# A change to a kernel

A Trainium2 kernel in raw Bass. Each change is traced through the code before it is run; then its result is given, and at the end why.

## The inputs

From the reference program:

~~~python
D_MODEL = 1024
BATCH = 1
SEQ = 512
DEPTH = 1
ROPE_THETA = 500000.0
EPS = 1e-6
Q_BLOCK = 128
A_HEADS = 8
A_KV_HEADS = 2
A_HEAD_DIM = 64
A_ROT_DIM = A_HEAD_DIM // 4
IDX_HEADS = 8
IDX_DIM = 64
IDX_ROT_DIM = IDX_DIM // 4
INDEX_TOPK_MAX = 256
B_HEADS = 8
B_Q_RANK = 256
B_KV_RANK = 128
B_NOPE_DIM = 64
B_ROPE_DIM = 32
B_V_DIM = 64
D_FF = 2816
CONV_WIDTH = 3
A_Q_W = A_HEADS * A_HEAD_DIM
A_KV_W = A_KV_HEADS * A_HEAD_DIM
IDX_Q_W = IDX_HEADS * IDX_DIM
B_OUT_W = B_HEADS * B_V_DIM
IN_SPLITS = [A_Q_W, A_KV_W, A_KV_W, IDX_Q_W, IDX_DIM, IDX_HEADS,
             B_Q_RANK, B_KV_RANK, B_ROPE_DIM, D_MODEL, D_MODEL]
IN_PROJ_W = int(sum(IN_SPLITS))
IN_OFFSETS = [int(o) for o in np.cumsum(IN_SPLITS)[:-1]]
N_META = 16
GRID_W = 64
HEAD_DIM = 64
BLOCK = 128
A_HEADS_2 = 4
NA_ROWS_MAX = 8
NA_COLS = 16
C_HEADS = 8
C_KV_HEADS = 2
WINDOW = 128
T5_BUCKETS = 32
T5_MAX_DIST = 128
N_BRANCH = 3
BRANCH_W = 512
A_COLS = 3 * A_HEADS_2 * 2 * HEAD_DIM
NEG = -1e30
def setup_inputs(seed=0):
    out = dict(first_inputs(seed))
    for name, value in second_inputs(seed + 1).items():
        if name != "x":
            out[name + "_2"] = value
    return out
def setup_inputs(seed=0):
    import zlib
    import numpy as np
    out = dict(_drawn_inputs(seed))
    spreads = {}
    factors = {'norm_mix_g': 3.638,
     'idx_k_norm_g': 4.987,
     'q_a_norm_g': 8.0,
     'kv_a_norm_g': 8.0,
     'norm_ffn_g': 3.201,
     'conv_b': 5.322,
     'lambda_q2_2': 4.402,
     'lambda_k2_2': 8.0,
     'subln_gain_2': 2.935,
     'sink_logits_2': 8.0,
     'norm_ffn2_2': 3.074}
    for name, (base, spread) in spreads.items():
        noise = np.random.default_rng([zlib.crc32(name.encode()), seed]).standard_normal(out[name].shape)
        drawn = base * np.exp(spread * noise) if base else spread * noise
        out[name] = __import__('jax').numpy.asarray(drawn.astype(out[name].dtype))
    for name, factor in factors.items():
        out[name] = (out[name] * factor).astype(out[name].dtype)
    return out
~~~

## The kernel

This version passes the check below. Parts that the changes do not touch are left out, as marked.

~~~python
from contextlib import ExitStack
import math
import numpy as np
import concourse.bass as bass
from concourse import mybir
P = 128
D = 1024
SEQ = 512
META = 16
T = META + SEQ
KT = D // P
D_FF = 2816
F_TILES = D_FF // P
HALF = F_TILES // 2
TOPK = min(256, SEQ // 4)
EPS = 1e-6
# ... lines 17 to 19 left out
LINE = 2 * T - 1
# ... lines 21 to 32 left out
AX = mybir.AxisListType
VECTORS = [("norm_mix_g", 8), ("norm_ffn_g", 8), ("norm_final_g", 8), ("norm_ffn1_2", 8), ("norm_mix_2", 8),
           ("norm_ffn2_2", 8), ("final_norm_2", 8), ("q_a_norm_g", 2), ("kv_a_norm_g", 1), ("subln_gain_2", 1),
           ("idx_k_norm_g", 1)]
GAIN = {}
for _name, _n in VECTORS:
    GAIN[_name] = sum(n for _, n in VECTORS[:len(GAIN)])
N_VEC = sum(n for _, n in VECTORS)
IN1 = dict(a_q=0, a_k=512, a_v=640, i_q=768, i_k=1280, b_cq=1352, b_ckv=1608, b_kr=1736, g_a=1768, g_b=2792)
IN2 = dict(A2q=0, A2k=512, A2v=1024, B2q=1536, B2k=2048, B2v=2560, C2q=3072)
TILES = [(0, META)] + [(META + P * j, P) for j in range(SEQ // P)]
# ... lines 44 to 55 left out
    def turn(period, rot, rows, first=0):
        m = np.zeros((P, P), np.float32)
        f = np.zeros((P, 1), np.float32)
        inv = (np.float32(THETA) ** (-np.arange(0, rot, 2, dtype=np.float32) / np.float32(rot))).astype(np.float32)
        for base in range(first, rows, period):
            for d in range(rot // 2):
                m[base + rot // 2 + d, base + d] = -1.0
                m[base + d, base + rot // 2 + d] = 1.0
                f[base + d] = f[base + rot // 2 + d] = inv[d]
        return m, f
    turn_a, freq_a = turn(64, 16, P)
    turn_b, freq_b = turn(96, 32, 96, first=64)
    square = np.concatenate([np.eye(P, dtype=np.float32), turn_a, turn_b, freq_a, freq_b,
                             columns.astype(np.float32)], axis=1)
    return square, onehot, band
# ... lines 71 to 92 stand in the diff
    return phase[0] == "proj_out" or (phase[0] == "down" and phase[2] == 1)
def norm_events(count, split, summed=False):
    e = {"table_in": 1, "sq_ready": 0 if summed else count, "sq_used": 1 if summed else count, "root_ready": 1,
# ... lines 96 to 102 left out
def share_tiles(items, numbers, places, apart=()):
    tiles = [(n, k) for n in numbers for k in range(items[n][3])]
    at, out = 0, []
# ... lines 106 to 118 left out
def work_of_front():
    items, order, turned = [], [], []
# ... lines 121 to 123 left out
    def dense(n, first=0, end=None):
# ... lines 125 to 197 left out
BRANCHES = ("A2", "B2", "C2")
# ... lines 199 to 203 left out
def work_of_mixers():
    items, order = [], []
# ... lines 206 to 261 left out
    for turn, (name, i) in enumerate(TURNS):
# ... lines 263 to 270 left out
        before = BRANCHES[BRANCHES.index(name) - 1] if name != "A2" else None
# ... lines 272 to 323 left out
def events(phase):
    kind = phase[0]
    if kind == "norm":
        count, _, split = NORMS[phase[1]]
        return 1, norm_events(count, split, phase[1] in SUMMED)
# ... lines 329 to 338 left out
        e.update(s_full=48, scored=units, negm=units, probs=units, rinv=units, o_full=48, o_out=48,
                 o_hi=16, normal=32, pt_full=len(FRONT_TURNED), pt_a=len(FRONT_TURNED), o_low=4, turned=ropes, roped=ropes, rope_step=ropes,
                 cos_done=ropes, y_done=KT, added=KT, topped=4)
        return 1, e
    if kind == "mixers":
# ... lines 344 to 346 left out
        e.update(s_full=count["pair"], meta_scored=32, scored=UNITS, negm=UNITS, probs=UNITS, lam_step=16, mixed=32,
                 pt_full=len(TURNED), pt_a=len(TURNED), meta_full=len(META_TURNED),
                 meta_out=len(META_TURNED), o_low=4, o_full=48, rinv=16 + 64, o_out=48, o_hi=32, normal=64,
                 sink_exp=32, sink_sum=32, squares_in=4, o_root=4, o_rstd=4, o_scaled=4, gate_ready=gates,
                 y_done=branches, added=16, bias_ok=32)
        e.update({f"bias_in{r}": bias_landed(max(b for b in range(80) if b % RING == r)) for r in range(RING)})
        return 1, e
# ... lines 354 to 366 stand in the diff
        self.engine, self.turn = engine, 0
    def enter(self, index):
        self.before, self.turn = {}, 0
        for ph in PHASES[:index]:
# ... lines 371 to 376 stand in the diff
    def loop(self, first, last, body):
        with self.engine.Fori(first, last) as turn:
            self.turn = turn
            body(turn)
        self.turn = 0
    def straight(self, turn, body):
        self.turn = turn
        body(turn)
        self.turn = 0
def item_tiles(phase):
    return (HALF, HALF) if phase[0] == "down" else (KT, KT)
def more_tiles(index):
    for ph in PHASES[index + 1:]:
        if ph[0] in ("prologue", "index", "front", "mixers", "proj_out", "up", "down"):
# ... lines 391 to 397 stand in the diff
            return ctx.enter_context(nc.sbuf_tensor(name, shape, dt))
        def flat(ap):
            return ap.rearrange("p a b -> p (a b)")
        h = sb("h", [P, KT, T])
        xn_hi = sb("xn_hi", [P, KT, T], F32R)
        xn_lo = sb("xn_lo", [P, KT, T], F32R)
        hid_hi = sb("hid_hi", [P, HALF, T], F32R)
        hid_lo = sb("hid_lo", [P, HALF, T], F32R)
        merged = sb("merged", [P, KT, T])
# ... lines 407 to 409 left out
        qbuf = sb("qbuf", [P, 2, T])
        kbuf = sb("kbuf", [P, 2, T])
        vT = sb("vT", [P, T])
# ... lines 413 to 416 left out
        bias = sb("bias", [P, 2, 5, T])
        aux = sb("aux", [P, 7 * SEQ + 32])
        cos_a, sin_a = aux[:, 0:SEQ], aux[:, SEQ:2 * SEQ]
# ... lines 420 to 426 stand in the diff
        stats = sb("stats", [P, 44])
        eye, turn_a, turn_b = const[:, 0:P], const[:, P:2 * P], const[0:96, 2 * P:2 * P + 96]
# ... lines 429 to 447 left out
        tmp = [pt[:, b, :, :].rearrange("p a b -> p (a b)")[:, 0:T] for b in range(2)]
        square_sum = vT[:, :]
        root, rstd = vT[:, :], flat(v_tok[:, :, :])[:, 0:T]
        causal = [bias[:, 1, 1 + j, META:T] for j in range(4)]
        ping, rope_x = bias[:, 0, 0, META:T], bias[:, 1, 0, META:T]
        front_probs = [probs[:, 0, 0:SEQ], probs[:, 1, 0:SEQ], aux[:, 4 * SEQ:5 * SEQ], aux[:, 5 * SEQ:6 * SEQ]]
        front_rows = aux[:, 6 * SEQ:7 * SEQ].rearrange("p (t d) -> p t d", t=4)
# ... lines 455 to 460 stand in the diff
        isc = [bias[:, 0, 1 + j, META:T] for j in range(4)]
        flat_bias = bias[:, :, :, :].rearrange("p a b c -> p (a b c)")
# ... lines 463 to 474 left out
        mx, negm, rowsum, rinv = small[:, 0:2], small[:, 2:4], small[:, 4:6], small[:, 6:8]
        neg_lam, lam = small[:, 10:11], small[:, 12:16]
# ... lines 477 to 483 stand in the diff
        sco = ctx.enter_context(nc.psum_tensor("sco", [P, 4, 512], F32))
        turned_of = [acc[:, 2, :], sco[:, 3, :]]
# ... lines 486 to 493 left out
        S = {name: ctx.enter_context(nc.semaphore(name)) for name in EVENTS}
# ... lines 495 to 500 left out
        dve_setup, out_turned, out_copied, bias_zero, rotary_in = (
            ctx.enter_context(nc.semaphore(s)) for s in
# ... lines 503 to 520 left out
        def span(ap, blk):
            return ap[:, META:T] if blk == 1 else ap.rearrange("p (s n) -> p s n", s=2)
        def banks(ps, first, blk, rows=slice(0, P)):
            return ps[rows, first, 0:SEQ] if blk == 1 else ps[rows, first:first + 2, 0:T // 2]
        def one(ap):
            return ap.rearrange("p a t -> p (a t)")
        def one_col(table3, row, f):
            return table3[:, row, bass.ds(f, 1)]
        def norm_of(name, blk):
# ... lines 530 to 532 left out
                return (lambda k: merged[:, k, :]), cq_hi, cq_lo
            if name == "kv_a_norm_g":
                return (lambda k: merged[:, 2, :]), ckv_hi, ckv_lo
# ... lines 536 to 541 stand in the diff
                return qbuf[0:96, at % 2, META:T], turn_b, cos_b, sin_b, 96
            return (queries_a[at] if kind == "aq" else kbuf[:, at, META:T]), turn_a, cos_a, sin_a, P
        def front_values(u):
# ... lines 545 to 688 left out
                    def turn(i):
                        rows(0, 1, w_out[ph[1]], i * (2 * P), KT)
                        rows(1, 1, w_out[ph[1]], i * (2 * P) + P, KT)
                    n.loop(0, 4, turn)
                elif kind == "up":
                    def turn(i):
                        rows(0, 1, w_up[ph[1]], i * P + ph[2] * HALF * P, KT)
                        rows(1, 1, w_up[ph[1]], i * P + (ph[2] * HALF * P + D_FF), KT)
                        if ph == ("up", 1, 0):
                            copy_row(lines_dram.ap(), line_dram.ap()[1], i, LINE, P)
# ... lines 699 to 703 left out
                    def turn(i):
                        rows(0, 1, w, i * (2 * P), HALF)
                        rows(1, 1, w, i * (2 * P) + P, HALF)
                        if ph == ("down", 1, 0):
                            for head in range(2):
                                copy_row(near_dram.ap(), line_dram.ap()[0, 4:12], i * 2 + head, NEAR, P)
                        elif ph in (("down", 1, 1), ("down", 2, 0)):
                            copy_row(grids_dram.ap(), rpb_dram.ap().rearrange("h r c -> h (r c)"), i + 4 * (ph[1] - 1),
                                     GRID, GRID_W)
# ... lines 713 to 716 left out
            sp.wait_ge(out_done, 64)
        @block.gpsimd
        def _(pool):
# ... lines 720 to 725 stand in the diff
            for s in range(2):
                pool.memset(raw[s][:, :, :], 0.0).then_inc(fills, 1)
            for index, ph in enumerate(PHASES):
                n.enter(index)
                if sums_squares(ph):
# ... lines 731 to 736 stand in the diff
                                ins = pool.tensor_copy(square_sum[:, c0:T], probs[:, s, c0:T])
                            else:
                                ins = pool.tensor_tensor(square_sum[:, c0:T], square_sum[:, c0:T], probs[:, s, c0:T],
                                                         ALU.add)
                            ins.then_inc(S["sq_added"], 1)
                    n.straight(0, lambda i: add(i, True))
                    n.loop(1, 4, add)
                if ph == ("front",):
                    for what, j, *part in FRONT_ORDER:
                        if what == "rope":
                            x, _, cos, _, rows = rope_of(j)
                            pool.wait_ge(S[f"acc_free{j % 2}"], n.at(f"acc_free{j % 2}", k_of_item(j)))
                            pool.wait_ge(S["roped"], n.at("roped", ROPES[j]))
                            pool.tensor_tensor(rope_x[0:rows, :], x, cos[0:rows, :], ALU.mult).then_inc(S["cos_done"], 1)
# ... lines 751 to 754 left out
                        elif what == "turn" and j >= 31 and j % 2 and j + 2 < FRONT_VALUES:
                            for u in (j + 1, j + 2):
                                pool.wait_ge(S["rinv"], n.at("rinv", u + 1))
                                pool.tensor_scalar(front_probs[u % 4], front_probs[u % 4], rinv8[:, u % 8:u % 8 + 1], None,
                                                   ALU.mult).then_inc(S["normal"], 1)
                if ph == ("mixers",):
                    mask = columns.rearrange("p (a c) -> p a c", a=1).to_broadcast([P, NA_ROWS, GRID_W])
                    sums = 0
                    for what, j, *part in ORDER:
# ... lines 764 to 771 left out
                        elif what == "dense" and ITEMS[j][0] == "branch" and part[1] == 4 and ITEMS[j][1] != "A2":
                            sums += 1
                            pool.wait_ge(S["y_done"], n.at("y_done", KT + sums))
                            total = merged[:, ITEMS[j][2], META:T]
                            pool.tensor_tensor(total, total, gate_of[ITEMS[j][2]], ALU.add).then_inc(S["added"], 1)
# ... lines 777 to 783 stand in the diff
                    if x_ready:
# ... lines 785 to 791 stand in the diff
            def squares(count, blk, rows=P):
                for k in range(count):
                    pe.wait_ge(S["sq_ready"], n.at("sq_ready", k + 1))
                    for b, (c, size) in enumerate(segs(blk)):
# ... lines 796 to 801 stand in the diff
            def front():
                def dense(j, first, end):
                    kind, name, at, tiles = FRONT_ITEMS[j]
                    slot, k = j % 2, k_of_item(j)
                    if first == 0:
                        pe.wait_ge(S[f"split{slot}"], n.at(f"split{slot}", k))
                        pe.wait_ge(S[f"acc_free{slot}"], n.at(f"acc_free{slot}", k - 1))
# ... lines 809 to 813 left out
                    xh, xl = {"bq": (cq_hi, cq_lo), "bkv": (ckv_hi, ckv_lo)}.get(
# ... lines 815 to 821 left out
                    if end == tiles:
                        mm.then_inc(S[f"item_done{slot}"], 1)
# ... lines 824 to 1064 left out
            for index, ph in enumerate(PHASES):
                n.enter(index)
                kind = ph[0]
                if kind == "setup":
# ... lines 1069 to 1085 left out
                    for b in range(3):
                        size = min(352, LINE - 352 * b)
# ... lines 1088 to 1115 left out
                elif kind == "index":
                    def turn(i):
                        item(1, 1, KT, P, xn_hi, xn_lo, 1)
                        pe.wait_ge(S["acc_free1"], n.at("acc_free1", 1))
                        pe.wait_ge(S["roped"], n.at("roped", 0))
                        partners(turn_a, qbuf[:, 0, :], P, 0)
                        pe.wait_ge(S["roped"], n.at("roped", 1))
                        for u in range(8):
                            hh, j = divmod(u, 4)
                            if u >= 3:
                                pe.wait_ge(S["relu_ready"], n.at("relu_ready", u - 2))
                            r = slice(64 * hh, 64 * hh + 64)
                            pe.matmul(sco[:, 1 + u % 3, :], qbuf[r, 0, META + P * j:META + P * j + P],
                                      kbuf[r, 1, META:T], start=True, stop=True).then_inc(S["dots_full"], 1)
                    n.loop(0, 4, turn)
                elif kind == "front":
                    front()
                elif kind == "mixers":
# ... lines 1134 to 1143 stand in the diff
                    else:
                        n.straight(0, lambda i: turn(i, "hid_ready" if kind == "down" else "xn_ready"))
                        n.loop(1, turns, turn)
# ... lines 1147 to 1156 left out
        def _(act):
            n = Tally(act)
            def split_hi(slot, k, tiles):
                act.wait_ge(S[f"raw_in{slot}"], n.at(f"raw_in{slot}", 32 * k))
                act.wait_ge(S[f"item_done{slot}"], n.at(f"item_done{slot}", k - 1))
                act.activation(w_hi[slot][:, 0:tiles, :], raw[slot][:, 0:tiles, :], ACT.Copy).then_inc(
                    S[f"hi_ready{slot}"], 1)
            def table_for(func, k=1):
                act.wait_ge(S["table_in"], n.at("table_in", k - 1))
                act.activation(small[0:1, 71:72], small[0:1, 34:35], func).then_inc(S["table_in"], 1)
# ... lines 1167 to 1169 left out
            def norm(name, blk, split_first=False):
                count, rows, split = NORMS[name]
                src, hi, _ = norm_of(name, blk)
                c0 = META if blk == 1 else 0
# ... lines 1174 to 1183 left out
                act.activation(span(root, blk), banks(sco, 2, blk), ACT.Sqrt, scale=1.0 / (count * rows),
                               bias=eps).then_inc(S["root_ready"], 1)
# ... lines 1186 to 1191 left out
            def front(following):
                def take_item(j):
# ... lines 1194 to 1209 left out
                    elif kind == "gate":
# ... lines 1211 to 1214 left out
                        act.activation(gates_a[at] if name == "A1" else gates_b[at], acc[:, slot, :], ACT.Tanh,
                                       scale=0.5).then_inc(free, 1)
# ... lines 1217 to 1391 left out
            for index, ph in enumerate(PHASES):
                n.enter(index)
                kind = ph[0]
                own, following = item_tiles(ph), more_tiles(index)
# ... lines 1396 to 1409 left out
                elif kind == "prologue":
# ... lines 1411 to 1428 left out
                    act.wait_ge(S["acc_free0"], n.at("acc_free0", 3))
                    act.wait_ge(S["acc_free1"], n.at("acc_free1", 2))
                elif kind == "index":
                    def turn(i):
                        take(1, 1, qbuf[:, 0, META:T])
                        split_hi(1, 2, KT)
                        for u in range(8):
                            act.wait_ge(S["dots_full"], n.at("dots_full", u + 1))
                            if u >= 2:
                                act.wait_ge(S["isc_added"], n.at("isc_added", u - 1))
                            act.activation(probs[:, u % 2, 0:SEQ], sco[:, 1 + u % 3, :], ACT.Relu,
                                           scale=0.125).then_inc(S["relu_ready"], 1)
# ... lines 1441 to 1447 left out
                    mixers(following)
                elif kind == "resplit":
# ... lines 1450 to 1456 stand in the diff
                        for s in range(2):
                            if tiles[s]:
                                split_hi(s, 2, tiles[s])
                            if sums_squares(ph):
# ... lines 1461 to 1495 stand in the diff
                act.wait_ge(out_turned, g + 1)
                act.activation(x_tok[:, j, 512 * half:512 * half + 512], acc[:, g % 2, :], ACT.Copy).then_inc(
                    out_copied, 1)
        @block.vector
        def _(dve):
            n = Tally(dve)
            steps = [0]
            def step(ins):
                steps[0] += 1
                ins.then_inc(dve_setup, 1)
                dve.wait_ge(dve_setup, steps[0])
            top_steps = [0]
            def top(ins):
                top_steps[0] += 1
                ins.then_inc(top_step, 1)
# ... lines 1511 to 1521 left out
            def split_lo(slot, k, tiles):
                dve.wait_ge(S[f"hi_ready{slot}"], n.at(f"hi_ready{slot}", k))
                dve.tensor_tensor(w_lo[slot][:, 0:tiles, :], raw[slot][:, 0:tiles, :],
                                  w_hi[slot][:, 0:tiles, :].bitcast(F32), ALU.subtract).then_inc(S[f"split{slot}"], 1)
            def norm(name, blk):
# ... lines 1527 to 1529 left out
                c0 = META if blk == 1 else 0
# ... lines 1531 to 1549 left out
            def rotate(k, x, cos, sin, rows, bank, outs):
# ... lines 1551 to 1557 left out
                for dst in outs:
                    last = dve.tensor_tensor(dst, x[0:rows, META:T], partner[0:rows, :], ALU.add)
# ... lines 1560 to 1643 left out
            def mixers(following):
# ... lines 1645 to 1685 left out
                def mix_maps(pair):
# ... lines 1687 to 1696 left out
                    for to, size, at in ((0, SEQ, META), (SEQ, META, 0)):
                        last = dve.scalar_tensor_tensor(out=first[:, to:to + size], in0=second[:, at:at + size],
# ... lines 1699 to 1794 left out
            for index, ph in enumerate(PHASES):
                n.enter(index)
                kind = ph[0]
                own, following = item_tiles(ph), more_tiles(index)
                if kind == "setup":
                    dve.wait_ge(vec_turned, 3)
                    dve.wait_ge(fills, 4)
# ... lines 1802 to 1807 stand in the diff
                        size = min(352, LINE - 352 * b)
                        last = dve.tensor_scalar(lines_u[:, 352 * b:352 * b + size], sco[0:12, b, 0:size], 8.0, None,
                                                 ALU.mult)
# ... lines 1811 to 1813 left out
                    dve.tensor_scalar(rpb_pad[:, 48:79], rpb_rows, 8.0, None, ALU.mult).then_inc(tables, 1)
# ... lines 1815 to 1863 left out
                elif kind == "index":
                    def turn(i):
                        split_lo(1, 2, KT)
                        rotate(1, qbuf[:, 0, :], cos_a, sin_a, P, 0, [qbuf[:, 0, META:T]])
                        for u in range(8):
                            hh, j = divmod(u, 4)
                            dve.wait_ge(S["relu_ready"], n.at("relu_ready", u + 1))
                            dve.wait_ge(S["isc_added"], n.at("isc_added", max(u - 3, 0)))
                            w = index_w[:, j, bass.ds(i * 2 + hh, 1)]
                            dve.scalar_tensor_tensor(out=isc[j], in0=probs[:, u % 2, 0:SEQ], scalar=w,
                                                     in1=isc[j], op0=ALU.mult, op1=ALU.add).then_inc(
                                S["isc_added"], 1)
# ... lines 1876 to 1878 left out
                elif kind == "front":
                    dve.wait_ge(S["causal_in"], n.at("causal_in", 0))
                    for hh in range(2):
                        dve.tensor_copy(kbuf[64:96, hh, META:T], qbuf[64:96, 1, META:T]).then_inc(rotary_in, 1)
                    front(following)
                elif kind == "mixers":
                    mixers(following)
                elif kind == "resplit":
# ... lines 1887 to 1893 stand in the diff
                    factor = 0.5 if ph != ("down", 1, ph[2] if kind == "down" else 0) else 1.0
                    def turn(i, tiles=own):
                        for s in range(2):
                            dve.wait_ge(S[f"item_done{s}"], n.at(f"item_done{s}", 1))
                            x = span(one(h[:, bass.ds(i * 2 + s, 1), :]), blk)
                            dve.scalar_tensor_tensor(out=x, in0=banks(acc, 2 * s, blk), scalar=factor, in1=x,
# ... lines 1900 to 1941 stand in the diff
    "meta_tokens_2", "t5_table_2", "w_ffn1_in_2", "w_ffn1_out_2", "w_in_2", "lambda_q1_2", "lambda_k1_2",
    "lambda_q2_2", "lambda_k2_2", "natten_rpb_2", "sink_logits_2", "w_branch_2", "w_gate_2", "w_out_2",
# ... lines 1944 to 1950 left out
    arrays.update(c_square=square, c_onehot=onehot, c_band=band)
# ... lines 1952 to 1957 left out
~~~

## The check

Each version is built for the chip and then run in the instruction-level simulator with its race detector on. The run must end, and the outputs must be finite and agree with the reference within bounds. A version can fail by a data race, a semaphore race, a deadlock, NaN or inf, wrong values, a read of memory that it has not written, or a refusal by the build. The simulator fills memory that was never written with NaN and refuses most reads of bytes that still belong to an earlier tile.

## Change 1, to the kernel above

~~~diff
--- before.py
+++ after.py
@@ -71,22 +71,20 @@
 PHASES = [("setup",), ("norm", "norm_mix_g", 1), ("prologue",), ("norm", "idx_k_norm_g", 1), ("norm", "q_a_norm_g", 1),
           ("norm", "kv_a_norm_g", 1), ("rope",), ("index",), ("ready",),
           ("front",), ("resplit", 1), ("proj_out", 1),
-          ("norm", "norm_ffn_g", 1), ("up", 1, 0), ("down", 1, 0), ("up", 1, 1), ("down", 1, 1),
-          ("norm", "norm_final_g", 1),
-          ("norm", "norm_ffn1_2", 2), ("up", 2, 0), ("down", 2, 0), ("up", 2, 1), ("down", 2, 1),
+          ("up", 1, 0), ("down", 1, 0), ("up", 1, 1), ("down", 1, 1),
+          ("up", 2, 0), ("down", 2, 0), ("up", 2, 1), ("down", 2, 1),
           ("norm", "norm_mix_2", 2), ("mixers",), ("resplit", 2), ("proj_out", 2),
-          ("norm", "norm_ffn2_2", 1), ("up", 3, 0), ("down", 3, 0), ("up", 3, 1), ("down", 3, 1),
+          ("up", 3, 0), ("down", 3, 0), ("up", 3, 1), ("down", 3, 1),
           ("norm", "final_norm_2", 1)]
-NORMS = {name: (KT, P, name not in ("norm_final_g", "final_norm_2"))
-         for name in ("norm_mix_g", "norm_ffn_g", "norm_final_g", "norm_ffn1_2", "norm_mix_2", "norm_ffn2_2",
-                      "final_norm_2")}
+NORMS = {name: (KT, P, name != "final_norm_2") for name in ("norm_mix_g", "norm_mix_2", "final_norm_2")}
 NORMS.update(idx_k_norm_g=(1, 64, False), q_a_norm_g=(2, P, True), kv_a_norm_g=(1, P, True))
 def items(n0, n1):
     e = {}
     for s, k in ((0, n0), (1, n1)):
         e.update({f"raw_in{s}": 32 * k, f"hi_ready{s}": k, f"split{s}": k, f"item_done{s}": k, f"acc_free{s}": k})
     return e
-SUMMED = ("norm_ffn_g", "norm_final_g", "norm_mix_2", "norm_ffn2_2", "final_norm_2")
+SUMMED = ("norm_mix_2", "final_norm_2")
+UNSCALED = {("proj_out", 1): GAIN["norm_ffn_g"], ("down", 1, 1): N_VEC, ("proj_out", 2): GAIN["norm_ffn2_2"]}
 def columns_of(phase):
     return 2 if phase == ("up", 2, 0) or phase == ("up", 2, 1) or phase[0:2] == ("down", 2) else 1
 def sums_squares(phase):
@@ -354,13 +352,26 @@
     if kind == "resplit":
         return 1, {"xhi_ready": KT, "xn_ready": KT}
     if kind in ("proj_out", "down"):
-        return 4, {**items(1, 1), **({"sq_ready": 2, "sq_added": 2} if sums_squares(phase) else {})}
+        e = {**items(1, 1), **({"sq_ready": 2, "sq_added": 2} if sums_squares(phase) else {})}
+        if phase in UNSCALED:
+            e.update({"xhi_ready": 2, "xn_ready": 2})
+        if phase == ("down", 1, 1):
+            e.update({"gain_sq_ready": 2, "gain_sq_added": 2})
+        return 4, e
     if kind == "up":
-        e = {**items(1, 1), "hid_hi": 1, "hid_ready": 1}
+        e = {**items(1, 1), "hid_hi": 1, "hid_ready": 1, "silu_ready": 1, "hid_ready_f32": 1}
         if phase[1] == 1:
-            e.update({"conv_last": 2, "conv_mid": 2, "silu_ready": 1, "hid_ready_f32": 1})
+            e.update({"conv_last": 2, "conv_mid": 2, "conv_done": 2})
         return HALF, e
     return 1, {"sq_added": 1} if kind == "setup" else {}
+def events_once(phase):
+    if phase == ("up", 2, 0):
+        return {"table_in": 1, "sums_joined": 1, "sq_used": 2, "root_ready": 2, "rstd_ready": 2, "h_scaled": KT}
+    if phase[0] == "up" and phase[2] == 0:
+        return {"table_in": 1, "sq_used": 1, "root_ready": 1, "rstd_ready": 1}
+    if phase == ("down", 1, 0):
+        return {"meta_z": 1, "meta_hi": 1, "meta_sq": 1, "meta_done": 1}
+    return {}
 ROUNDER = 1.5 * 2.0 ** 23
 class Tally:
     def __init__(self, engine):
@@ -371,6 +382,8 @@
             turns, e = events(ph)
             for name, k in e.items():
                 self.before[name] = self.before.get(name, 0) + turns * k
+            for name, k in events_once(ph).items():
+                self.before[name] = self.before.get(name, 0) + k
         self.turns, self.each = events(PHASES[index])
     def at(self, event, k):
         return self.turn * self.each.get(event, 0) + (self.before.get(event, 0) + k)
@@ -391,7 +404,7 @@
             return item_tiles(ph)
     return 0, 0
 SETUP_LOADS = len(VECTORS) + 4 + 3 + 1 + 5
-EVENTS = sorted({name for ph in PHASES for name in events(ph)[1]})
+EVENTS = sorted({name for ph in PHASES for name in [*events(ph)[1], *events_once(ph)]})
 def build(nc, A, out):
     with ExitStack() as ctx:
         def sb(name, shape, dt=F32):
@@ -420,7 +433,7 @@
         cos_b, sin_b = aux[0:96, 2 * SEQ:3 * SEQ], aux[0:96, 3 * SEQ:4 * SEQ]
         const = sb("const", [P, 3 * P + 2 + GRID_W])
         ones = sb("ones", [P, P])
-        gains = sb("gains", [P, 64])
+        gains = sb("gains", [P, N_VEC + KT])
         conv = sb("conv", [P, 4, 2 * F_TILES])
         small = sb("small", [P, 72])
         index_w = sb("index_w", [P, 4, 8])
@@ -455,6 +468,11 @@
         queries_a = [qbuf[:, 0, META:T], qbuf[:, 1, META:T], aux[:, 2 * SEQ:3 * SEQ], aux[:, 3 * SEQ:4 * SEQ]]
         gates_b = [merged[:, m, META:T] for m in range(KT)]
         gates_a = [*causal[0:3], rope_x, cos_a, sin_a, causal[3], ping]
+        scaled = [qbuf[:, s, :] for s in range(2)]
+        gain_square, gain_sum = [bias[:, 0, s, :] for s in range(2)], bias[:, 0, 2, :]
+        joined_sum, first_root, first_rstd = bias[:, 0, 3, :], bias[:, 0, 4, :], bias[:, 1, 0, :]
+        joined_root = bias[:, 1, 3, :]
+        meta_z, meta_square = (bias[:, 1, 1 + s, 0:KT * META].rearrange("p (k t) -> p k t", k=KT) for s in range(2))
         partner = flat(o_tok[:, :, :])[:, 0:SEQ]
         x_tok = flat(merged[:, :, :])[:, 0:4 * D].rearrange("p (j d) -> p j d", j=4)
         meta_tok = flat(probs[:, :, :])[0:META, 0:D]
@@ -477,7 +495,7 @@
         sinks, max8 = small[:, 16:24], small[:, 26:34]
         mx4, negm4, rowsum8, rinv8 = stats[:, 0:4], stats[:, 4:8], stats[:, 8:16], stats[:, 16:24]
         sink_exp8, o_squares, o_root, o_rstd = stats[:, 24:32], stats[:, 32:36], stats[:, 36:40], stats[:, 40:44]
-        eps = small[:, 34:35]
+        eps, eps_squared = small[:, 34:35], small[:, 35:36]
         posq_i, posq = small[:, 36:40].bitcast(I32), small[:, 40:44]
         table = small[0:32, 48:60]
         acc = ctx.enter_context(nc.psum_tensor("acc", [P, 4, 512], F32))
@@ -536,6 +554,8 @@
             if not NORMS[name][2]:
                 return (lambda k: h[:, k, :]), (lambda k: h[:, k, :]), None
             return (lambda k: h[:, k, :]), xn_hi, xn_lo
+        def merged_tile(phase_number, k):
+            return k if phase_number == 1 else 4 + k if k < KT - 1 else 0
         def rope_of(n):
             kind, _, at, _ = FRONT_ITEMS[n]
             if kind == "bq":
@@ -720,6 +740,7 @@
             n = Tally(pool)
             pool.memset(ones[:, :], 1.0).then_inc(fills, 1)
             pool.memset(vec_rows, 0.0).then_inc(fills, 1)
+            pool.memset(eps_squared, EPS * EPS)
             pool.memset(eps, EPS).then_inc(fills, 1)
             pool.memset(square_sum, 0.0).then_inc(S["sq_added"], 1)
             pool.memset(rpb_pad, NEG).then_inc(fills, 1)
@@ -731,6 +752,15 @@
                     c0 = META if columns_of(ph) == 1 else 0
                     def add(i, first=False):
                         for s in range(2):
+                            if ph == ("down", 1, 1):
+                                pool.wait_ge(S["gain_sq_ready"], n.at("gain_sq_ready", s + 1))
+                                pool.wait_ge(S["gain_sq_added"], n.at("gain_sq_added", s))
+                                if first and s == 0:
+                                    ins = pool.tensor_copy(gain_sum[:, META:T], gain_square[s][:, META:T])
+                                else:
+                                    ins = pool.tensor_tensor(gain_sum[:, META:T], gain_sum[:, META:T],
+                                                             gain_square[s][:, META:T], ALU.add)
+                                ins.then_inc(S["gain_sq_added"], 1)
                             pool.wait_ge(S["sq_ready"], n.at("sq_ready", s + 1))
                             pool.wait_ge(S["sq_added"], n.at("sq_added", s))
                             if first and s == 0:
@@ -777,7 +807,7 @@
         @block.tensor
         def _(pe):
             n = Tally(pe)
-            def item(slot, k, tiles, m, xh, xl, blk, x_ready=None):
+            def item(slot, k, tiles, m, xh, xl, blk, x_ready=None, place=lambda t: t):
                 pe.wait_ge(S[f"split{slot}"], n.at(f"split{slot}", k))
                 pe.wait_ge(S[f"acc_free{slot}"], n.at(f"acc_free{slot}", k - 1))
                 for t in range(tiles):
@@ -785,7 +815,7 @@
                         pe.wait_ge(S[x_ready], n.at(x_ready, t + 1 - tiles))
                     for w, x in ((w_hi, xh), (w_hi, xl), (w_lo, xh)):
                         for b, (c, size) in enumerate(segs(blk)):
-                            mm = pe.matmul(acc[0:m, 2 * slot + b, 0:size], w[slot][:, t, 0:m], x[:, t, c:c + size],
+                            mm = pe.matmul(acc[0:m, 2 * slot + b, 0:size], w[slot][:, t, 0:m], x[:, place(t), c:c + size],
                                            start=(t == 0 and w is w_hi and x is xh),
                                            stop=(t == tiles - 1 and w is w_lo))
                 mm.then_inc(S[f"item_done{slot}"], 1)
@@ -796,6 +826,18 @@
                         mm = pe.matmul(sco[:, 2 + b, 0:size], ones[0:rows, :], probs[0:rows, k % 2, c:c + size],
                                        start=(k == 0), stop=(k == count - 1))
                     mm.then_inc(S["sq_used"], 1)
+            def sums(number):
+                if number == 2:
+                    pe.wait_ge(S["sums_joined"], n.at("sums_joined", 1))
+                    pe.matmul(sco[:, 2, :], ones[:, :], joined_sum[:, META:T], start=True, stop=True)
+                    pe.matmul(sco[:, 3, 0:META], ones[:, :], gain_sum[:, 0:META], start=True, stop=True).then_inc(
+                        S["sq_used"], 1)
+                    pe.matmul(sco[:, 1, :], ones[:, :], square_sum[:, META:T], start=True, stop=True).then_inc(
+                        S["sq_used"], 1)
+                else:
+                    pe.wait_ge(S["sq_added"], n.at("sq_added", 0))
+                    pe.matmul(sco[:, 2, :], ones[:, :], square_sum[:, META:T], start=True, stop=True).then_inc(
+                        S["sq_used"], 1)
             def partners(matrix, x, rows, bank):
                 pe.matmul(sco[0:rows, bank, 0:SEQ], matrix[0:rows, 0:rows], x[0:rows, META:T], start=True,
                           stop=True).then_inc(S["turned"], 1)
@@ -1134,10 +1176,14 @@
                     mixers()
                 elif kind in ("proj_out", "up", "down"):
                     blk = columns_of(ph)
-                    tiles, xh, xl = (HALF, hid_hi, hid_lo) if kind == "down" else (KT, xn_hi, xn_lo)
+                    tiles, xh, xl = (KT, xn_hi, xn_lo) if kind == "up" else (item_tiles(ph)[0], hid_hi, hid_lo)
+                    def place(t):
+                        return merged_tile(ph[1], t) if kind == "proj_out" else t
                     def turn(i, x_ready=None):
-                        item(0, 1, tiles, P, xh, xl, blk, x_ready=x_ready)
-                        item(1, 1, tiles, P, xh, xl, blk)
+                        item(0, 1, tiles, P, xh, xl, blk, x_ready=x_ready, place=place)
+                        if x_ready and kind == "up":
+                            sums(ph[1])
+                        item(1, 1, tiles, P, xh, xl, blk, place=place)
                     turns = HALF if kind == "up" else 4
                     if kind == "up" and ph[2] == 1:
                         n.loop(0, turns, turn)
@@ -1450,7 +1496,8 @@
                     c0 = META
                     for k in range(KT):
                         act.wait_ge(S["added"], n.at("added", k + 1 - KT))
-                        act.activation(xn_hi[:, k, c0:T], merged[:, k, c0:T], ACT.Copy).then_inc(S["xhi_ready"], 1)
+                        act.activation(hid_hi[:, merged_tile(ph[1], k), c0:T], merged[:, k, c0:T], ACT.Copy).then_inc(
+                            S["xhi_ready"], 1)
                 elif kind in ("proj_out", "down"):
                     blk = columns_of(ph)
                     def turn(i, tiles=own):
@@ -1461,35 +1508,67 @@
                                 c0 = META if blk == 1 else 0
                                 act.wait_ge(S[f"acc_free{s}"], n.at(f"acc_free{s}", 1))
                                 act.wait_ge(S["sq_added"], n.at("sq_added", 0))
+                                if ph == ("down", 1, 1):
+                                    act.wait_ge(S["gain_sq_added"], n.at("gain_sq_added", 0))
+                                    act.activation(gain_square[s][:, c0:T], one(h[:, bass.ds(i * 2 + s, 1), c0:T]),
+                                                   ACT.Square, scale=gains[:, bass.ds(i * 2 + (GAIN["norm_final_g"] + s), 1)]
+                                                   ).then_inc(S["gain_sq_ready"], 1)
                                 act.activation(probs[:, s, c0:T], one(h[:, bass.ds(i * 2 + s, 1), c0:T]),
                                                ACT.Square).then_inc(S["sq_ready"], 1)
+                            if ph in UNSCALED:
+                                act.activation(one(xn_hi[:, bass.ds(i * 2 + s, 1), META:T]),
+                                               one(h[:, bass.ds(i * 2 + s, 1), META:T]), ACT.Identity,
+                                               scale=gains[:, bass.ds(i * 2 + (UNSCALED[ph] + s), 1)]).then_inc(
+                                    S["xhi_ready"], 1)
+                    if ph == ("down", 1, 0):
+                        act.wait_ge(S["meta_z"], n.at("meta_z", 1))
+                        act.activation(xn_hi[:, :, 0:META], meta_z, ACT.Copy).then_inc(S["meta_hi"], 1)
+                        act.activation(meta_square, h[:, :, 0:META], ACT.Square).then_inc(S["meta_sq"], 1)
                     n.loop(0, 3, turn)
                     n.straight(3, lambda i: turn(i, following))
                 elif kind == "up":
                     blk = columns_of(ph)
                     c0 = META if blk == 1 else 0
-                    def turn(i, tiles=own):
+                    def roots():
+                        table_for(ACT.Sqrt)
+                        act.wait_ge(S["sq_used"], n.at("sq_used", 1))
+                        act.wait_ge(S["rstd_ready"], n.at("rstd_ready", 0))
+                        if ph[1] == 2:
+                            act.activation(joined_root[:, META:T], sco[:, 2, :], ACT.Sqrt, scale=1.0 / D,
+                                           bias=eps_squared)
+                            act.activation(joined_root[:, 0:META], sco[:, 3, 0:META], ACT.Sqrt, scale=1.0 / D,
+                                           bias=eps).then_inc(S["root_ready"], 1)
+                            act.wait_ge(S["sq_used"], n.at("sq_used", 2))
+                            act.activation(first_root[:, META:T], sco[:, 1, :], ACT.Sqrt, scale=1.0 / D, bias=eps).then_inc(
+                                S["root_ready"], 1)
+                        else:
+                            act.activation(root[:, META:T], sco[:, 2, :], ACT.Sqrt, scale=1.0 / D, bias=eps).then_inc(
+                                S["root_ready"], 1)
+                    def turn(i, tiles=own, first=False):
+                        split_hi(0, 2, tiles[0])
+                        if first:
+                            roots()
                         if ph[1] == 1:
                             for s in range(2):
                                 f = i + (ph[2] * HALF + s * F_TILES)
-                                act.wait_ge(S[f"item_done{s}"], n.at(f"item_done{s}", 1))
-                                act.activation(kbuf[:, s, META:T], acc[:, 2 * s, 0:SEQ], ACT.Identity,
+                                if s == 1:
+                                    split_hi(1, 2, tiles[1])
+                                act.wait_ge(S[f"acc_free{s}"], n.at(f"acc_free{s}", 1))
+                                act.activation(kbuf[:, s, META:T], scaled[s][:, META:T], ACT.Identity,
                                                scale=one_col(conv, 2, f), bias=one_col(conv, 3, f)).then_inc(
                                     S["conv_last"], 1)
-                                split_hi(s, 2, tiles[s])
+                            act.wait_ge(S["conv_done"], n.at("conv_done", 1))
+                            act.activation(vT[:, META:T], kbuf[:, 0, META:T], ACT.Silu).then_inc(S["silu_ready"], 1)
+                        else:
                             act.wait_ge(S["acc_free0"], n.at("acc_free0", 1))
-                            act.activation(vT[:, META:T], kbuf[:, 0, META:T], ACT.Silu).then_inc(S["silu_ready"], 1)
-                            act.wait_ge(S["hid_ready_f32"], n.at("hid_ready_f32", 1))
-                        else:
-                            act.wait_ge(S["item_done0"], n.at("item_done0", 1))
-                            act.wait_ge(S["acc_free1"], n.at("acc_free1", 0))
-                            act.activation(span(vT[:, :], blk), banks(acc, 0, blk), ACT.Silu).then_inc(S["acc_free0"], 1)
-                            for s in range(2):
-                                split_hi(s, 2, tiles[s])
-                            act.wait_ge(S["acc_free1"], n.at("acc_free1", 1))
+                            act.activation(vT[:, c0:T], scaled[0][:, c0:T], ACT.Silu).then_inc(S["silu_ready"], 1)
+                            split_hi(1, 2, tiles[1])
+                        act.wait_ge(S["hid_ready_f32"], n.at("hid_ready_f32", 1))
                         act.activation(one(hid_hi[:, bass.ds(i, 1), c0:T]), tmp[0][:, c0:T], ACT.Copy).then_inc(
                             S["hid_hi"], 1)
-                    n.loop(0, HALF - 1, turn)
+                    if ph[2] == 0:
+                        n.straight(0, lambda i: turn(i, own, True))
+                    n.loop(1 - ph[2], HALF - 1, turn)
                     n.straight(HALF - 1, lambda i: turn(i, following))
             for g in range(8):
                 j, half = divmod(g, 2)
@@ -1802,6 +1881,8 @@
                     step(dve.tensor_copy(gains[:, 0:N_VEC], acc[:, 3, 0:N_VEC]))
                     g = GAIN["subln_gain_2"]
                     step(dve.tensor_scalar(gains[:, g:g + 1], gains[:, g:g + 1], 1.0 - LAM_INIT, None, ALU.mult))
+                    ga, gb = GAIN["norm_final_g"], GAIN["norm_ffn1_2"]
+                    step(dve.tensor_tensor(gains[:, N_VEC:N_VEC + KT], gains[:, ga:ga + KT], gains[:, gb:gb + KT], ALU.mult))
                     step(dve.tensor_copy(conv[:, :, :],
                                          sco[:, 3, 0:256].rearrange("p (w f) -> p w f", w=4)[:, :, 0:2 * F_TILES]))
                     for b in range(3):
@@ -1887,7 +1968,8 @@
                     c0 = META
                     for k in range(KT):
                         dve.wait_ge(S["xhi_ready"], n.at("xhi_ready", k + 1))
-                        dve.tensor_tensor(xn_lo[:, k, c0:T], merged[:, k, c0:T], xn_hi[:, k, c0:T].bitcast(F32),
+                        m = merged_tile(ph[1], k)
+                        dve.tensor_tensor(hid_lo[:, m, c0:T], merged[:, k, c0:T], hid_hi[:, m, c0:T].bitcast(F32),
                                           ALU.subtract).then_inc(S["xn_ready"], 1)
                 elif kind in ("proj_out", "down"):
                     blk = columns_of(ph)
@@ -1900,42 +1982,97 @@
                                                      op0=ALU.mult, op1=ALU.add).then_inc(S[f"acc_free{s}"], 1)
                             if tiles[s]:
                                 split_lo(s, 2, tiles[s])
+                            if ph in UNSCALED:
+                                at = bass.ds(i * 2 + s, 1)
+                                dve.wait_ge(S["xhi_ready"], n.at("xhi_ready", s + 1))
+                                dve.scalar_tensor_tensor(out=one(xn_lo[:, at, META:T]), in0=one(h[:, at, META:T]),
+                                                         scalar=gains[:, bass.ds(i * 2 + (UNSCALED[ph] + s), 1)],
+                                                         in1=one(xn_hi[:, at, META:T]).bitcast(F32), op0=ALU.mult,
+                                                         op1=ALU.subtract).then_inc(S["xn_ready"], 1)
+                    if ph == ("down", 1, 0):
+                        g = GAIN["norm_ffn1_2"]
+                        dve.tensor_tensor(meta_z, h[:, :, 0:META],
+                                          gains[:, g:g + KT].rearrange("p (k t) -> p k t", t=1).to_broadcast([P, KT, META]),
+                                          ALU.mult).then_inc(S["meta_z"], 1)
+                        dve.wait_ge(S["meta_hi"], n.at("meta_hi", 1))
+                        dve.tensor_tensor(xn_lo[:, :, 0:META], meta_z, xn_hi[:, :, 0:META].bitcast(F32), ALU.subtract)
+                        dve.wait_ge(S["meta_sq"], n.at("meta_sq", 1))
+                        dve.tensor_reduce(gain_sum[:, 0:META], meta_square.rearrange("p k t -> p t k"), AX.X,
+                                          ALU.add).then_inc(S["meta_done"], 1)
+                    if ph == ("down", 2, 0):
+                        dve.wait_ge(S["h_scaled"], n.at("h_scaled", 0))
                     n.loop(0, 3, turn)
                     n.straight(3, lambda i: turn(i, following))
                 elif kind == "up":
                     blk = columns_of(ph)
                     c0 = META if blk == 1 else 0
-                    def turn(i, tiles=own):
-                        if ph[1] == 1:
-                            for s in range(2):
+                    def reciprocals():
+                        dve.wait_ge(S["root_ready"], n.at("root_ready", 1))
+                        source = joined_root if ph[1] == 2 else root
+                        dve.reciprocal(rstd[:, c0:T], source[:, c0:T]).then_inc(S["rstd_ready"], 1)
+                        dve.wait_ge(S["rstd_ready"], n.at("rstd_ready", 1))
+                    def join_sums():
+                        dve.wait_ge(S["meta_done"], n.at("meta_done", 0))
+                        dve.wait_ge(S["gain_sq_added"], n.at("gain_sq_added", 0))
+                        dve.wait_ge(S["sq_added"], n.at("sq_added", 0))
+                        dve.scalar_tensor_tensor(out=joined_sum[:, META:T], in0=square_sum[:, META:T], scalar=eps,
+                                                 in1=gain_sum[:, META:T], op0=ALU.mult, op1=ALU.add).then_inc(
+                            S["sums_joined"], 1)
+                    def scale(s):
+                        dve.wait_ge(S[f"item_done{s}"], n.at(f"item_done{s}", 1))
+                        dve.tensor_tensor(span(scaled[s], blk), banks(acc, 2 * s, blk), span(rstd, blk), ALU.mult).then_inc(
+                            S[f"acc_free{s}"], 1)
+                    def turn(i, tiles=own, first=False, stream=False):
+                        if first:
+                            if ph[1] == 2:
+                                join_sums()
+                            split_lo(0, 2, tiles[0])
+                            reciprocals()
+                        for s in range(2):
+                            scale(s)
+                            if s or not first:
+                                split_lo(s, 2, tiles[s])
+                            if ph[1] == 1:
                                 f = i + (ph[2] * HALF + s * F_TILES)
-                                y = kbuf[:, s, :]
+                                y, u = kbuf[:, s, :], scaled[s]
                                 dve.wait_ge(S["conv_last"], n.at("conv_last", s + 1))
-                                dve.scalar_tensor_tensor(out=y[:, META + 1:T], in0=acc[:, 2 * s, 0:SEQ - 1],
+                                dve.scalar_tensor_tensor(out=y[:, META + 1:T], in0=u[:, META:T - 1],
                                                          scalar=one_col(conv, 1, f), in1=y[:, META + 1:T],
                                                          op0=ALU.mult, op1=ALU.add).then_inc(S["conv_mid"], 1)
                                 dve.wait_ge(S["conv_mid"], n.at("conv_mid", s + 1))
-                                dve.scalar_tensor_tensor(out=y[:, META + 2:T], in0=acc[:, 2 * s, 0:SEQ - 2],
+                                dve.scalar_tensor_tensor(out=y[:, META + 2:T], in0=u[:, META:T - 2],
                                                          scalar=one_col(conv, 0, f), in1=y[:, META + 2:T],
-                                                         op0=ALU.mult, op1=ALU.add).then_inc(S[f"acc_free{s}"], 1)
-                                split_lo(s, 2, tiles[s])
-                            dve.wait_ge(S["silu_ready"], n.at("silu_ready", 1))
+                                                         op0=ALU.mult, op1=ALU.add).then_inc(S["conv_done"], 1)
+                        if stream:
+                            dve.scalar_tensor_tensor(out=one(h[:, bass.ds(i - 1, 1), META:T]),
+                                                     in0=one(h[:, bass.ds(i - 1, 1), META:T]),
+                                                     scalar=gains[:, bass.ds(i + (GAIN["norm_final_g"] - 1), 1)],
+                                                     in1=first_rstd[:, META:T], op0=ALU.mult, op1=ALU.mult).then_inc(
+                                S["h_scaled"], 1)
+                        dve.wait_ge(S["silu_ready"], n.at("silu_ready", 1))
+                        if ph[1] == 1:
+                            dve.wait_ge(S["conv_done"], n.at("conv_done", 2))
+                        else:
                             dve.wait_ge(S["acc_free1"], n.at("acc_free1", 1))
-                            dve.tensor_tensor(tmp[0][:, META:T], vT[:, META:T], kbuf[:, 1, META:T], ALU.mult).then_inc(
-                                S["hid_ready_f32"], 1)
-                        else:
-                            split_lo(0, 2, tiles[0])
-                            dve.wait_ge(S["acc_free0"], n.at("acc_free0", 1))
-                            dve.wait_ge(S["item_done1"], n.at("item_done1", 1))
-                            dve.wait_ge(S["hid_ready"], n.at("hid_ready", 0))
-                            dve.tensor_tensor(span(tmp[0], blk), span(vT[:, :], blk), banks(acc, 2, blk), ALU.mult).then_inc(
-                                S["acc_free1"], 1)
-                            split_lo(1, 2, tiles[1])
+                        other = kbuf[:, 1, :] if ph[1] == 1 else scaled[1]
+                        dve.tensor_tensor(tmp[0][:, c0:T], vT[:, c0:T], other[:, c0:T], ALU.mult).then_inc(
+                            S["hid_ready_f32"], 1)
+                        if first and ph[1] == 2:
+                            dve.wait_ge(S["root_ready"], n.at("root_ready", 2))
+                            dve.reciprocal(first_rstd[:, META:T], first_root[:, META:T]).then_inc(S["rstd_ready"], 1)
+                            dve.wait_ge(S["rstd_ready"], n.at("rstd_ready", 2))
                         dve.wait_ge(S["hid_hi"], n.at("hid_hi", 1))
                         dve.tensor_tensor(one(hid_lo[:, bass.ds(i, 1), c0:T]), tmp[0][:, c0:T],
                                           one(hid_hi[:, bass.ds(i, 1), c0:T]).bitcast(F32), ALU.subtract).then_inc(
                             S["hid_ready"], 1)
-                    n.loop(0, HALF - 1, turn)
+                    start = 0
+                    if ph[2] == 0:
+                        n.straight(0, lambda i: turn(i, own, True))
+                        start = 1
+                    if ph == ("up", 2, 0):
+                        n.loop(1, 1 + KT, lambda i: turn(i, own, False, True))
+                        start = 1 + KT
+                    n.loop(start, HALF - 1, turn)
                     n.straight(HALF - 1, lambda i: turn(i, following))
 _FLOATS = [name for name, _ in VECTORS] + [
     "x", "w_in", "w_uq", "w_uk", "w_uv", "w_branch_a", "w_branch_b", "w_out", "w_up", "conv_w", "conv_b", "w_down",
~~~

### Trace

1. Hunks in order.
 - PHASES, NORMS, SUMMED, UNSCALED: five norm phases go. Three producer phases now write gain-only operands.
 - `events`, `events_once`, Tally, EVENTS: per-phase and once-only counts.
 - `gains` grows to 69 columns. New aliases are `scaled` (qbuf), `gain_square`, `gain_sum`, `joined_sum`, `first_root`, `first_rstd`, `joined_root`, `meta_z`, `meta_square` (bias), and `eps_squared` (small 35).
 - `merged_tile` maps the resplit output into hid_hi/hid_lo.
 - Pool: memset of `eps_squared`; second sum in ("down",1,1).
 - PE: `place`, and `sums` into sco banks 1, 2, 3.
 - ACT: resplit target, gain squares, xn_hi, meta work, `roots`, new up turn.
 - DVE: product of gains, xn_lo, meta work, `join_sums`, `scale`, `stream`, new up turn.

2. Algebra. With S = sum h², G = sum (g1 h)², the two chained norms give h·g1·g2/sqrt(G/D + eps·(S/D + eps)). `join_sums` forms eps·S + G. `joined_root` is sqrt(that/D + `eps_squared`), and `eps_squared` is EPS·EPS. These agree. Meta columns skip the first norm: `meta_z` uses norm_ffn1_2 only, and their root uses gain_sum/D + eps. Also right. The conv in up 1 reads `scaled`, after the per-token factor, so shifting tokens is sound: `u[:, META:T - 1]` to `y[:, META + 1:T]` is 511 to 511.

3. Gains. N_VEC = 56+2+1+1+1 = 61, plus 8 = 69. The new product is written to 61..68 after the copy of 0:61 went through `step`, which waits. ("down",1,1) reads column 2i+61+s, last 2·3+61+1 = 68. In bounds. Stream reads 16 + i - 1 for i = 1..8, columns 16..23. Right.

4. Counts of `xn_ready`. Resplit gives 8; proj_out waits before+t-7, so t=0 needs the first tile, t=7 all. Proj_out then adds 4·2 = 8, and up 1's first item waits the same way on those. Up 2 uses the 8 from ("down",1,1), up 3 the 8 from proj_out 2. Each tile's increment follows its own write in order 2i+s. Closed.

5. Does proj_out overwrite its own operand? It writes xn_hi/xn_lo while later turns still read merged data. PE now reads hid_hi/hid_lo through `place(t)`: phase 1 slots 0..7; phase 2 slots 4..10 and then 0 for k=7. Resplit writes the same indices. All are distinct and below 11. Whether mixers or front still read those hid slots when resplit starts lies in omitted lines; slot 0 in phase 2 is written last, after the full `added` count. No printed conflict.

6. First turn of ("up",1,0). ACT: split_hi(0,2) waits item_done0; `roots` waits sq_used 1. PE: item 0, sums, item 1; sums needs sq_added from proj_out. DVE: split_lo(0), root_ready, reciprocal, waits rstd_ready, scale(0), gives acc_free0. ACT writes kbuf[0], conv_last 1; then split_hi(1) waits item_done1 before it waits acc_free1. DVE scale(1), split_lo(1) gets hi_ready1, then conv_last 2. conv_done 1 releases Silu; silu_ready releases the product; hid_ready_f32 releases hid_hi; hid_hi releases hid_lo. No cycle. Middle turn 5 is the same without roots, with DVE splitting slot 0 after scale(0); ACT split_hi(0) comes first. Last turn 10 uses `following`.

7. Is vT safe as square_sum, root and silu output? Up 1 and 3: ACT writes root after sq_used; DVE reads it, then gives acc_free0 or conv_done, which ACT waits for before Silu. Up 2: DVE's join read precedes sums_joined, PE's read of square_sum precedes sq_used 2, and ACT waits for 2 before Silu. Next turn's Silu follows a DVE increment issued after the earlier product. Closed.

8. Up 2 turn 0. DVE joins before split_lo(0), so PE's sums_joined wait ends. PE writes sco 2 and 3 (sq_used 1) and then sco 1 (sq_used 2). ACT reads 2 and 3 while PE may write 1: different banks, which the Trainium skill's PSUM page allows. `first_rstd` is waited for at rstd_ready 2 before turn 1. DVE trips: straight 0, loop 1..8, loop 9, straight 10; ACT and PE make 11 also. h_scaled reaches 8, and ("down",2,0) waits for 8 before updating h. The earlier ACT reads of h ended at xhi_ready, which DVE waited for. Meta columns of h stay unscaled, as required.

9. Same-engine reads on DVE. The Trainium skill (VectorE) says DRAIN does not make read-after-write safe. `scale` to conv: conv_last follows ACT's acc_free wait. conv_mid and conv_done 2 cover kbuf. acc_free1 is waited for in the other phases before scaled[1] is read. meta_z is covered by meta_hi, rstd by its own wait, h in UNSCALED by xhi_ready after ACT's acc_free wait, and the hid_lo subtract by hid_hi. Closed.

10. WAR on `scaled`. ACT reads it for conv_last or Silu; DVE waits conv_last s+1 or silu_ready in the same turn before the next scale. tmp[0]: DVE waits hid_hi before going on. hid_hi[0] written in up turn 0 follows item_done of that phase, so PE's proj_out or down reads are over. Closed.

11. Meta path in ("down",1,0). DVE writes meta_z, ACT waits, writes xn_hi meta and meta_square; DVE waits both. Up 1 reads only META:T of xn, so there is no overlap. gain_sum meta and token columns have different writers, and both are waited for in join_sums before PE's read. The xn_lo meta write has no increment but precedes later DVE increments after more DVE work, among them the ones PE waits for.

12. Gain squares. ACT waits gain_sq_added for the former turn, and pool waits s+1 and its own earlier add. Turn 0 copies at s = 0, the rest add: 8 tiles. Square with scale g gives (g h)². DVE joins at 8. Right.

13. Bias region. Front's causal/isc uses end before down 1. The last new read is `first_rstd` in up 2 turn 8; mixers come after up 2's second half and down. The moment of the mixers' bias loads stands in omitted lines, so this cannot be settled from print. Likewise any foreign wait on `dve_setup`, which gains one increment.

14. Operands. ACT scale and DVE scalar are [P,1]; `scale` has one PSUM input; Pool touches only SBUF. The `eps_squared` memset carries no increment, but pool's later increments precede up 2 by far. Column 35 lies between eps and posq_i. Growth is 20 bytes per partition; nine semaphores are added.

15. Weighing. No printed line fails. The riskiest new accesses are the in-place h scaling, closed by `dve.wait_ge(S["h_scaled"], n.at("h_scaled", 0))` and the rstd_ready 2 wait, and the hid slots in resplit, where only omitted lines could upset it. The forecast is a pass, with remaining doubt on early users of bias and hid.

Verdict before the run: it passes the check (chance of passing: 76 in 100).

### Result

The version passed the check. It also gave the right result on a Trainium2 chip.

## Why change 1 passed

A near version failed with a data race:

~~~text
RaceCondition: Single-core race (core 0)
WRITE(vT) without proper synchronization with prior op READ(vT) which is PE instruction #3584, but this WRITE is only synchronized with PE instructions through #3583.
Prior Instruction I-4823 :  PE Matmult out=[dt.float32@sco_set+512:[[2048, 128], [1, 512]]] in=[dt.float32@vT_set+16:[[528, 128], [1, 512]], dt.float32@ones_set:[[128, 128], [1, 128]]] start_tensor_calc=True stop_tensor_calc=True tile_size=(128, 128) tile_position=(0, 0)  update:S[sq_used]++1
[cut]
~~~

From that version to this one:

~~~diff
--- before.py
+++ after.py
@@ -472,4 +472,5 @@
         gain_square, gain_sum = [bias[:, 0, s, :] for s in range(2)], bias[:, 0, 2, :]
         joined_sum, first_root, first_rstd = bias[:, 0, 3, :], bias[:, 0, 4, :], bias[:, 1, 0, :]
+        joined_root = bias[:, 1, 3, :]
         meta_z, meta_square = (bias[:, 1, 1 + s, 0:KT * META].rearrange("p (k t) -> p k t", k=KT) for s in range(2))
         partner = flat(o_tok[:, :, :])[:, 0:SEQ]
@@ -1534,7 +1535,8 @@
                         act.wait_ge(S["rstd_ready"], n.at("rstd_ready", 0))
                         if ph[1] == 2:
-                            act.activation(root[:, META:T], sco[:, 2, :], ACT.Sqrt, scale=1.0 / D, bias=eps_squared)
-                            act.activation(root[:, 0:META], sco[:, 3, 0:META], ACT.Sqrt, scale=1.0 / D, bias=eps).then_inc(
-                                S["root_ready"], 1)
+                            act.activation(joined_root[:, META:T], sco[:, 2, :], ACT.Sqrt, scale=1.0 / D,
+                                           bias=eps_squared)
+                            act.activation(joined_root[:, 0:META], sco[:, 3, 0:META], ACT.Sqrt, scale=1.0 / D,
+                                           bias=eps).then_inc(S["root_ready"], 1)
                             act.wait_ge(S["sq_used"], n.at("sq_used", 2))
                             act.activation(first_root[:, META:T], sco[:, 1, :], ACT.Sqrt, scale=1.0 / D, bias=eps).then_inc(
@@ -2007,5 +2009,6 @@
                     def reciprocals():
                         dve.wait_ge(S["root_ready"], n.at("root_ready", 1))
-                        dve.reciprocal(rstd[:, c0:T], root[:, c0:T]).then_inc(S["rstd_ready"], 1)
+                        source = joined_root if ph[1] == 2 else root
+                        dve.reciprocal(rstd[:, c0:T], source[:, c0:T]).then_inc(S["rstd_ready"], 1)
                         dve.wait_ge(S["rstd_ready"], n.at("rstd_ready", 1))
                     def join_sums():
~~~

The easiest place to break is turn 0 of `("up", 2, 0)`, because `square_sum` and `root` both name `vT[:, :]`. PE's third matmul there reads `square_sum[:, META:T]` into `sco[:, 1, :]`, and only the second `sq_used` increment reports it.

ACT starts its first Sqrt after `n.at("sq_used", 1)`, which covers the matmuls into banks 2 and 3 only. This version sends that Sqrt to `joined_root = bias[:, 1, 3, :]`, a slice distinct from the other new bias aliases. The first ACT write of vT in that turn is then the Silu, issued after the wait for `sq_used` 2.

The near version wrote `root[:, META:T]` at that point. Its message names the pair: a write of vT ordered only through PE #3583, against #3584, a matmul that reads vT and writes `sco_set+512`, which is bank 1. `source = joined_root if ph[1] == 2 else root` keeps the reader on the new place. In up 1 and up 3 the single matmul that reads vT is the one `sq_used` 1 reports, so `root` may stay there.

The rule, a write of vT ordered after every PE read of it, comes from the message and the code's counts.

The trace in hindsight. The forecast was right. Step 7 decided it: it followed vT as sum, root and Silu output, and ended up 2 on the wait for `sq_used` 2. It never said that up 2's first Sqrt avoids vT through `joined_root`, and step 15 ranked other accesses as riskiest.

Step 1 is false: "five norm phases go". Four go: norm_ffn_g, norm_final_g, norm_ffn1_2 and norm_ffn2_2.

Recounts agree: 61 and 69 gain columns, index 68, 8 `h_scaled`, 11 turns, 20 bytes, nine new events.

Steps 5 and 13 rested on left-out lines about the hid slots, the bias region and `dve_setup`; the pass in the simulator and the right result on the chip leave no failure there in those runs.

To carry over. When a buffer is both the source of several matmuls and the target of a later write under another name, check that the count waited for before that write includes the last matmul that reads it, not only the one whose result is used.
